# A change to a kernel

A Trainium2 kernel in Tile. Each change is traced through the code before it is run; then its result is given, and at the end why.

## The inputs

From the reference program:

~~~python
D_MODEL = 1024
BATCH = 1
SEQ = 512
DEPTH = 2
D_FF = 2816
PLE_DIM = 256
CONV_WIDTH = 3
CONV_CH = 512
S5_CH = 512
S5_GROUP = 16
S5_GROUPS = S5_CH // S5_GROUP
S5_STATE = 64
AB_IN = 3 * CONV_CH + S5_CH
N_HEADS = 8
HEAD_DIM = 128
N_KV_HEADS = 2
IDX_HEADS = 8
IDX_DIM = 64
TOPK_MAX = 256
Q_BLOCK = 128
C_SIZES = (N_HEADS * HEAD_DIM, N_KV_HEADS * HEAD_DIM, N_KV_HEADS * HEAD_DIM,
           IDX_HEADS * IDX_DIM, IDX_DIM, IDX_HEADS)
C_SPLITS = tuple(int(v) for v in np.cumsum(C_SIZES)[:-1])
C_IN = int(sum(C_SIZES))
ROPE_THETA = 500000.0
ROT_FRAC = 4
LN_EPS = 1e-5
DN_ALPHA = (2 * DEPTH) ** 0.25
DN_BETA = (8 * DEPTH) ** -0.25
N_EVEN = (DEPTH + 1) // 2
N_ODD = DEPTH // 2
kernel_name = 'hybrid_conv_s5_dsa_macaron_deepnorm'
~~~

The reference program's inputs, by name, type and shape:

~~~text
x: float32 [1, 512, 1024]
p: float32 [2, 1, 512, 256]
positions: int32 [1, 512]
ln_g: float32 [2, 3, 1024]
ln_b: float32 [2, 3, 1024]
ffn_w1: float32 [2, 2, 1024, 2816]
ffn_w3: float32 [2, 2, 1024, 2816]
ffn_w2: float32 [2, 2, 2816, 1024]
ple_w_proj: float32 [2, 256, 1024]
ple_w_gate: float32 [2, 1024, 1024]
ab_w_in: float32 [1, 1024, 2048]
ab_w_out: float32 [1, 1024, 1024]
conv_w: float32 [1, 3, 512]
s5_lam_re: float32 [1, 32, 64]
s5_lam_im: float32 [1, 32, 64]
s5_log_dt: float32 [1, 32]
s5_b_re: float32 [1, 32, 64, 16]
s5_b_im: float32 [1, 32, 64, 16]
s5_c_re: float32 [1, 32, 16, 64]
s5_c_im: float32 [1, 32, 16, 64]
s5_d: float32 [1, 512]
s5_w_glu: float32 [1, 512, 512]
s5_b_glu: float32 [1, 512]
c_w_in: float32 [1, 1024, 2120]
c_w_out: float32 [1, 1024, 1024]
~~~

## The kernel

This version passes the check below. Parts that the changes do not touch are left out, as marked.

~~~python
import math
from contextlib import ExitStack
import numpy as np
import concourse.bass as bass
import concourse.tile as tile
from concourse import mybir
from concourse._compat import with_exitstack
F = mybir.dt.float32
R = mybir.dt.float32r
I32 = mybir.dt.int32
AF = mybir.ActivationFunctionType
OP = mybir.AluOpType
P = 128
T = 512
HALF = T // 2
D = 1024
KD = D // P
FF = 2816
NF = FF // P
ALPHA = math.sqrt(2.0)
# ... lines 21 to 27 stand in the diff
FAR = -1.0e30
TOPK = 128
WI_SCALE = 8 ** -0.5 * 64 ** -0.5
QK_SCALE = P ** -0.5
def short_parts(x, n):
    out = []
    for _ in range(n):
        m, e = math.frexp(x)
        part = math.ldexp(math.floor(m * 256), e - 8)
        out.append(part)
        x -= part
# ... lines 39 to 49 stand in the diff
    def _load(self):
        i = self.loaded
        src = self.pieces[i]
        w = src.shape[-1]
        t = self.raw_pool.tile([P, WIDE], F, name="wraw", tag="wraw")
        self.nc.sync.dma_start(t[:, :w], src)
        self.raw[i] = (t, w)
        self.loaded += 1
    def _split(self):
# ... lines 59 to 61 left out
        t, w = self.raw.pop(i)
        hi = self.pool.tile([P, WIDE], R, name="whi", tag="whi")
        lo = self.pool.tile([P, WIDE], R, name="wlo", tag="wlo")
        self.nc.scalar.copy(hi[:, :w], t[:, :w])
        self.lo_engine.tensor_sub(lo[:, :w], t[:, :w], hi[:, :w].bitcast(F))
        self.got[i] = (hi, lo)
        self.split += 1
    def ahead(self):
        while self.loaded < min(self.n, self.freed + self.LOAD):
            self._load()
        while self.split < min(self.n, self.freed + self.SPLIT):
            self._split()
    def take(self):
        i = self.used
        while self.split <= i:
            self._split()
        self.used += 1
        return self.got.pop(i)
    def free(self, n=1):
        for _ in range(n):
            self.freed += 1
            self.ahead()
class Norm:
    def __init__(self, p, ln, h):
        self.p, self.ln, self.h = p, ln, h
        self.fwd, self.bk = {}, {}
        self.st = p.work.tile([P, 2, 2, 6], F, name="lnst")
    def banks(self, q):
        if q not in self.fwd:
            tag = "L" if q == 0 else ("U" if self.h == 0 else "D")
            self.fwd[q] = [self.p.bank(tag) for _ in range(2)]
        return self.fwd[q]
    def transposes(self, js):
        p = self.p
        for q in range(2):
            for j in js:
                t0 = self.h * HALF + q * P
                b = self.banks(q)[j // 4]
                p.nc.tensor.transpose(b[:, (j % 4) * P:(j % 4 + 1) * P], p.u[:, j, t0:t0 + P], p.ident)
# ... lines 101 to 111 stand in the diff
        v.tensor_scalar(y.bitcast(I32), y.bitcast(I32), -1.0, float(0x5F3759DF), op0=OP.mult, op1=OP.add)
        v.tensor_scalar(n, n, -0.5, None, op0=OP.mult)
        for _ in range(3):
            v.tensor_mul(z, y, y)
            v.tensor_mul(z, z, n)
            v.scalar_tensor_tensor(y, z, 1.5, y, op0=OP.add, op1=OP.mult)
        v.scalar_tensor_tensor(m, mv[:, :, 0], -1.0, y, op0=OP.mult, op1=OP.mult)
        self.y, self.m = y, m
        self.tn = [p.work.tile([P, D], F, name="tn", tag="t4") for _ in range(2)]
    def scale(self, c):
        nc = self.p.nc
        for q in range(2):
            o, i = self.tn[q][:, c * T:(c + 1) * T], self.banks(q)[c]
            y, m = self.y[:, q:q + 1], self.m[:, q:q + 1]
            if q == 0:
                nc.scalar.activation(o, i, AF.Identity, bias=m, scale=y)
            else:
# ... lines 129 to 135 stand in the diff
                p.nc.tensor.transpose(b[:, s * HALF + q * P:s * HALF + (q + 1) * P],
                                      self.tn[q][:, (2 * jp + s) * P:(2 * jp + s + 1) * P], p.ident)
    def out(self, jp):
        p, nc = self.p, self.p.nc
        cols = slice(self.h * HALF, (self.h + 1) * HALF)
        xh, xl = p.x
        for s in range(2):
# ... lines 143 to 170 stand in the diff
    def __init__(self, ctx, tc, a):
        self.ctx, self.tc, self.nc, self.a = ctx, tc, tc.nc, a
        nc = self.nc
        ctx.enter_context(tc.manual_schedule())
        self.keep = ctx.enter_context(tc.tile_pool(name="keep", bufs=1))
        self.work = ctx.enter_context(tc.tile_pool(name="work", bufs=2))
# ... lines 177 to 187 stand in the diff
        self.lnw = self.keep.tile([P, 6, 2, KD], F, name="lnw")
        self.bgs = None
        self.pending = None
    def bank(self, tag):
        return self.psum.tile([P, T], F, name=tag, tag=tag, bufs={"U": 4, "D": 2, "L": 2}[tag])
    def pair(self):
        return tuple(self.pairs.tile([P, KD, T], R, name=f"x{s}", tag=f"x{s}") for s in "hl")
    def bg(self, n=1):
        for _ in range(n):
            if self.bgs is not None and next(self.bgs, self) is self:
                self.bgs = None
    def bg_all(self):
        while self.bgs is not None:
            self.bg()
    def mm(self, out, w, x, ks, xs, cols, first=True, last=True):
        (wh, wl), (xh, xl) = w, x
        n = len(ks)
        for i, (k, xk) in enumerate(zip(ks, xs)):
            s = slice(k * P, (k + 1) * P)
            for j, (p, q) in enumerate(((wh, xh), (wh, xl), (wl, xh))):
# ... lines 208 to 213 stand in the diff
        self.mm(b, w, self.x, range(KD), range(KD), slice(0, T))
        self.ws.free()
        return b
    def group(self, done):
        ws = self.ws
        w = [ws.take() for _ in range(4)]
        p = [self.bank("U") for _ in range(4)]
        for h in range(2):
            cols = slice(h * HALF, (h + 1) * HALF)
            for m in range(0, 4, 2):
                for k in range(KD):
                    for q in (m, m + 1):
# ... lines 226 to 234 stand in the diff
        p = [self.bank("U") for _ in range(4)]
        for k in range(KD):
            for q in range(4):
                self.mm(p[q], w[q], self.x, [k], [k], slice(0, T), k == 0, k == KD - 1)
        for m in range(0, 4, 2):
            ws.free(2)
            done(m, p[m:m + 2])
    def split_pair(self, pair, j, src, lo=None):
        nc = self.nc
        hi, low = pair
        nc.scalar.copy(hi[:, j, :], src)
        (lo or nc.gpsimd).tensor_sub(low[:, j, :], src, hi[:, j, :].bitcast(F))
    def begin(self):
        nc, ws = self.nc, self.ws
        self.x = self.pair()
        ws._load()
        for k in range(KD):
            nc.sync.dma_start(self.u[:, k, :], self.a["x"][:, k, :])
            if k in (1, 3, 5):
                ws._load()
        nc.scalar.dma_start(self.lnw, self.a["lnw"])
        io = self.work.tile([P, P], I32, name="io", tag="t4")
        nc.gpsimd.iota(io, pattern=[[1, P]], base=0, channel_multiplier=-1)
        nc.vector.tensor_scalar(self.ident, io, 0.0, None, op0=OP.is_equal)
        ws._split()
        for k in range(KD):
            self.split_pair(self.x, k, self.u[:, k, :], nc.vector if k % 3 else nc.gpsimd)
            if k in (1, 3, 5):
                ws._split()
    def gate(self, pa, pb, g, i):
        nc = self.nc
        t = self.work.tile([P, 2, T], F, name="gt", tag="t4")
        nc.scalar.activation(t[:, 0], pa, AF.Silu)
        nc.vector.scalar_tensor_tensor(t[:, 1], t[:, 0], 0.5, pb, op0=OP.mult, op1=OP.mult)
        self.split_pair(g, i, t[:, 1])
    def ffn(self, ln, bg=0):
        ws = self.ws
        for c, (f0, f1) in enumerate(CHUNKS):
            g = self.pair()
            f = f0
            if c == 0:
                run = self.group if self.pending else self.group_whole
                run(lambda m, b: self.gate(b[0], b[1], g, m // 2))
                self.pending = None
# ... lines 279 to 287 left out
            if c < len(CHUNKS) - 1:
                for j in range(KD):
                    self.down(ws.take(), 0, g, range(n), j, c == 0)
                    ws.free()
                    self.bg(bg)
            else:
                self.bg_all()
                n -= TAIL
                per = KD // n
                for j in range(KD):
                    if j % per == 0:
                        w = ws.take()
                    self.down(w, (j % per) * n, g, range(n), j, False)
                    if j % per == per - 1:
                        ws.free()
                self.tail(g, n, ln)
    def down(self, w, k0, g, fs, j, first):
        d = self.bank("D")
        self.mm(d, w, g, range(k0, k0 + len(fs)), fs, slice(0, T))
        self.add_u(self.u[:, j, :], d, first)
    def add_u(self, u, d, first):
        if first:
            self.nc.vector.scalar_tensor_tensor(u, u, ALPHA, d, op0=OP.mult, op1=OP.add)
        else:
            self.nc.vector.tensor_add(u, u, d)
# ... lines 313 to 318 stand in the diff
            if h == 1:
                self.x = self.pair()
            for jp in range(4):
                d = self.bank("D")
                for s in range(2):
                    o = d[:, s * HALF:(s + 1) * HALF]
# ... lines 325 to 330 stand in the diff
                self.add_u(uu, d.rearrange("p (s t) -> p s t", s=2), False)
                if jp:
# ... lines 333 to 338 stand in the diff
        n, r, e = (pool.tile(shape, F, name=f"ex{s}", tag=f"e{s}") for s in "nre")
        c = pool.tile(shape, F, name="exc", tag="ec")
        v.tensor_scalar(c, x, -150.0, 100.0, op0=OP.max, op1=OP.min)
        v.tensor_scalar(n, c, 1.4426950408889634, ROUND, op0=OP.mult, op1=OP.add)
        yield
        v.tensor_scalar(n, n, ROUND, None, op0=OP.subtract)
        v.scalar_tensor_tensor(r, n, -0.693359375, c, op0=OP.mult, op1=OP.add)
        yield
        v.scalar_tensor_tensor(r, n, 2.12194440e-4, r, op0=OP.mult, op1=OP.add)
        v.tensor_scalar(n, n, -127.0, 128.0, op0=OP.max, op1=OP.min)
        yield
        v.tensor_scalar(n.bitcast(I32), n, 127.0, 8388608.0, op0=OP.add, op1=OP.mult)
        v.tensor_scalar(e, r, 1 / 5040, None, op0=OP.mult)
        yield
        for k in (720, 120, 24, 6, 2, 1):
            v.scalar_tensor_tensor(e, e, 1.0 / k, r, op0=OP.add, op1=OP.mult)
            yield
        v.scalar_tensor_tensor(out, e, 1.0, n, op0=OP.add, op1=OP.mult)
        yield
    def sin_cos(self, pool, sin, cos, x, shape):
        v = self.nc.vector
        n, r, q, s = (pool.tile(shape, F, name=f"sc{s}", tag=f"e{s}") for s in "nrec")
        src = x
        for big in (8192.0, 1.0):
            v.tensor_scalar(n, src, 1 / (math.pi * big), ROUND, op0=OP.mult, op1=OP.add)
# ... lines 364 to 366 left out
            for part in PI_PARTS:
                v.scalar_tensor_tensor(r, n, -part * big, src, op0=OP.mult, op1=OP.add)
                src = r
                yield
        v.tensor_scalar(s, n, 0.5, -0.25, op0=OP.mult, op1=OP.add)
        yield
        v.tensor_scalar(s, s, ROUND, ROUND, op0=OP.add, op1=OP.subtract)
        yield
        v.scalar_tensor_tensor(n, s, -2.0, n, op0=OP.mult, op1=OP.add)
        yield
        v.tensor_scalar(n, n, -2.0, 1.0, op0=OP.mult, op1=OP.add)
# ... lines 378 to 381 left out
        for out, k0 in ((sin, 15), (cos, 14)):
            v.tensor_scalar(out, q, (-1) ** (k0 // 2) / f(k0), None, op0=OP.mult)
            yield
            for k in range(k0 - 2, 1, -2):
                v.scalar_tensor_tensor(out, out, (-1) ** (k // 2) / f(k), q, op0=OP.add, op1=OP.mult)
                yield
        v.scalar_tensor_tensor(sin, sin, 1.0, r, op0=OP.add, op1=OP.mult)
# ... lines 389 to 391 left out
        v.scalar_tensor_tensor(cos, cos, 1.0, n, op0=OP.add, op1=OP.mult)
        yield
    def cmul(self, pool, out, a, b, shape, tag):
        v = self.nc.vector
        t = pool.tile(shape, F, name="cm", tag=tag)
# ... lines 397 to 401 left out
        t = pool.tile(shape, F, name="cm", tag=tag)
# ... lines 403 to 407 left out
    def s5_setup(self, es):
        nc, a = self.nc, self.a
        v = nc.vector
        pool = es.enter_context(self.tc.tile_pool(name="s5set", bufs=1))
        S = [P, 16]
        big = [pool.tile([P, 4096], F, name=f"big{i}", tag=f"big{i}") for i in range(2)]
# ... lines 414 to 418 left out
        t = {k: pool.tile(S, F, name=f"s5{k}") for k in
             ("dt", "mag", "th", "sn", "cs", "ar", "ai", "den", "fr", "fi", "x", "nr")}
# ... lines 421 to 428 left out
        yield from self.sin_cos(pool, t["sn"], t["cs"], t["th"], S)
        v.tensor_mul(t["ar"], t["mag"], t["cs"])
# ... lines 431 to 436 left out
        v.reciprocal(t["den"], t["den"])
        v.tensor_scalar(t["nr"], t["ar"], -1.0, None, op0=OP.add)
        yield
        for out, p, q, op in (("fr", "nr", "ai", OP.add), ("fi", "ai", "nr", OP.subtract)):
# ... lines 441 to 450 left out
        pt = [big[0][:, i * 2048:(i + 1) * 2048].rearrange("p (i k) -> p i k", k=P) for i in range(2)]
        tmp = big[1]
        e = [[pool.tile(S, F, name=f"e{i}{s}") for s in "ri"] for i in range(2)]
        def square(out, x):
# ... lines 455 to 457 left out
            v.scalar_tensor_tensor(out[1], x[0], 2.0, x[1], op0=OP.mult, op1=OP.mult)
        square(e[0], (t["cs"], t["sn"]))
# ... lines 460 to 462 left out
        v.memset(pt[0][:, :, 0:1], 1.0)
        v.memset(pt[1][:, :, 0:1], 0.0)
        cur, m = 1, 1
        while m < P:
            er, ei = (x[:, :, None].to_broadcast([P, 16, m]) for x in e[cur])
            lo = [x[:, :, 0:m] for x in pt]
            up = [x[:, :, m:2 * m] for x in pt]
# ... lines 470 to 487 left out
        packs = self.s5d = [self.dram.tile([P, 3584], F, name=f"s5d{i}") for i in range(4)]
        for f in range(4):
            for i in range(2):
                nc.gpsimd.dma_start(packs[f][:, i * 512:(i + 1) * 512].rearrange("p (q k) -> p q k", k=P),
                                    pt[i][:, 4 * f:4 * f + 4, :])
            yield
        C = [P, 16, 16]
# ... lines 495 to 504 stand in the diff
                rows = slice(64 * half, 64 * half + 64)
                o = dst[rows, :, 16 * half:16 * half + 16]
                if sign is None:
                    v.tensor_copy(o, src[rows])
# ... lines 509 to 532 stand in the diff
        cc = [[pool.tile(C, F, name=f"bb{i}{s}") for s in "ri"] for i in range(2)]
        c0 = [pool.tile([P, 16, 32], F, name=f"c0{s}") for s in "ri"]
        for s in range(2):
            nc.gpsimd.memset(c0[s], 0.0)
            v.tensor_copy(cc[0][s], bc[:, 2 + s])
            yield
        diagonal(c0[0], cc[0][0])
        yield
        diagonal(c0[1], cc[0][1], -1.0)
        yield
        for d in range(4):
            yield from self.cmul(pool, cc[1 - d % 2], ca, cc[d % 2], C, "cm")
            diagonal(CB[:, 0, :, d, :], cc[1 - d % 2][0])
            yield
            diagonal(CB[:, 1, :, d, :], cc[1 - d % 2][1], -1.0)
            yield
        yield
        for f in range(4):
            for r in range(2):
                nc.gpsimd.dma_start(packs[f][:, 2048 + r * 512:2048 + (r + 1) * 512],
                                    CB[:, r, 4 * f:4 * f + 4].rearrange("p i t c -> p (i t c)"))
        KB = big[0][:, :2048].rearrange("p (f d c) -> p f d c", f=4, d=4)
        nc.gpsimd.memset(KB, 0.0)
        yield
        pk = self.bank("L")
        for i in range(16):
# ... lines 559 to 568 stand in the diff
        for q in range(4):
            rows = slice(32 * q, 32 * q + 32)
            nc.scalar.copy(KB[rows, :, :, 32 * q:32 * q + 32],
                           pk[rows].rearrange("p (f d c) -> p f d c", f=4, d=4))
            yield
        for f in range(4):
            nc.gpsimd.dma_start(packs[f][:, 3072:3584], KB[:, f].rearrange("p d c -> p (d c)"))
        yield
    def mixer_ab(self, ln):
        nc, ws, a = self.nc, self.ws, self.a
        v = nc.vector
        es = ExitStack()
        pool = es.enter_context(self.tc.tile_pool(name="ab", bufs=1))
        small = pool.tile([P, 20], F, name="small")
# ... lines 583 to 588 stand in the diff
        def load(f):
            packs[f] = pool.tile([P, 3584], F, name="pack", tag="pack", bufs=2)
            nc.sync.dma_start(packs[f], self.s5d[f])
        load(0)
# ... lines 593 to 625 stand in the diff
                    v.tensor_tensor_scan(x, self.s5r[:, 4 * f + q:4 * f + q + 1].to_broadcast([P, P]), x, 0.0,
                                         op0=OP.mult, op1=OP.add)
            h = pool.tile([P, 2, 4, P + 2], F, name="hz", tag="hz", bufs=2)
            hz[f] = h
            nc.gpsimd.memset(h[:, :, :, 0:1], 0.0)
            t1 = self.work.tile([P, 2, T], F, name="m1", tag="t4")
            t2 = self.work.tile([P, 2, T], F, name="m2", tag="t4")
            v.tensor_mul(t1[:, 0], zz[:, 0], c)
            nc.gpsimd.tensor_mul(t1[:, 1], zz[:, 1], s)
            nc.gpsimd.tensor_mul(t2[:, 0], zz[:, 0], s)
            v.tensor_mul(t2[:, 1], zz[:, 1], c)
            t1, t2 = (t.rearrange("p r (q k) -> p r q k", q=4) for t in (t1, t2))
            v.tensor_sub(h[:, 0, :, 1:P + 1], t1[:, 0], t1[:, 1])
            nc.gpsimd.tensor_add(h[:, 1, :, 1:P + 1], t2[:, 0], t2[:, 1])
        def output(f):
# ... lines 641 to 647 stand in the diff
                                 start=d == 0, stop=False, skip_group_check=True)
            h = hz.pop(f)
            for t in range(4):
                for r in range(2):
                    for q in range(4):
# ... lines 653 to 659 stand in the diff
            self.split_pair(Y, 4 + f, z[:, f])
            if f + 2 < 4:
                load(f + 2)
        conv = {}
        def hc(ct):
            b = self.whole()
            conv[ct] = pool.tile([P, T], F, name="hc")
            nc.scalar.copy(conv[ct], b)
        def gc(ct):
            b = self.whole()
            uu = pool.tile([P, T + 2], F, name="uu")
            vv = pool.tile([P, T], F, name="vv")
            nc.gpsimd.memset(uu[:, 0:2], 0.0)
            v.tensor_mul(uu[:, 2:], conv[ct], b)
            conv[ct] = vv
            v.tensor_scalar(vv, uu[:, 0:T], cw[:, ct, 0:1], None, op0=OP.mult)
            for j in (1, 2):
                v.scalar_tensor_tensor(vv, uu[:, j:j + T], cw[:, ct, j:j + 1], vv, op0=OP.mult, op1=OP.add)
        def gb(ct):
            b = self.whole()
            vv = conv.pop(ct)
# ... lines 681 to 688 left out
        for i in range(2):
            w = ws.take()
            for s in range(2):
                b = self.bank("U")
                self.mm(b, w, Y, range(4 * s, 4 * s + 4), range(4, 8), slice(0, T))
                banks.append(b)
            ws.free()
        for f in range(4):
            t = self.work.tile([P, 2, T], F, name="gl", tag="t4")
            nc.scalar.activation(t[:, 0], banks[f], AF.Sigmoid, bias=bglu[:, f:f + 1])
            v.tensor_mul(t[:, 1], t[:, 0], z[:, f])
            self.split_pair(Y, 4 + f, t[:, 1])
        for j in range(KD):
            if j % 2 == 0:
                w = ws.take()
            self.down(w, (j % 2) * 4, Y, range(4), j, True)
            if j % 2:
                ws.free()
        self.tail(Y, 4, ln)
        es.close()
    def rope_setup(self, pool):
# ... lines 710 to 721 left out
        for i in range(2):
            sin, cos = self.rope[i]
            v.tensor_scalar(ang, pf, cst[:, i:i + 1], None, op0=OP.mult)
            yield
            yield from self.sin_cos(pool, sin, cos, ang, S)
            v.tensor_scalar(sin, sin, cst[:, 2 + i:3 + i], None, op0=OP.mult)
            yield
    def turn(self, x, i):
        nc = self.nc
        sin, cos = self.rope[i]
        rows = slice(0, 32 if i == 0 else P)
        mask = [(r + 16) % 32 if i == 0 else (r ^ 8 if r < 16 else r) for r in range(32)]
        sh = self.work.tile([P, 2, T], F, name="sh", tag="t4")
        nc.vector.stream_shuffle(sh[rows, 0], x[rows], mask)
        nc.vector.tensor_mul(sh[rows, 0], sh[rows, 0], sin[rows])
        nc.gpsimd.tensor_mul(sh[rows, 1], x[rows], cos[rows])
        nc.gpsimd.tensor_add(x[rows], sh[rows, 0], sh[rows, 1])
    def mixer_dsa(self, ln):
        nc, ws = self.nc, self.ws
        v = nc.vector
        es = ExitStack()
        pool = es.enter_context(self.tc.tile_pool(name="dsa", bufs=1))
        qi = pool.tile([P, 4, T], F, name="qi", tag="wide", bufs=2)
        ki = pool.tile([P, T], F, name="ki")
        q = pool.tile([P, 8, T], F, name="q")
        k = pool.tile([P, 2, T], F, name="k")
        vs = pool.tile([P, 4, 2 * P], F, name="vs")
        wi = pool.tile([P, 4, 8], F, name="wi")
        bias = [pool.tile([P, (i + 1) * P], F, name=f"bias{i}") for i in range(4)]
        nc.gpsimd.memset(bias[0], 0.0)
        nc.gpsimd.affine_select(bias[0], bias[0], pattern=[[-1, P]], compare_op=OP.is_ge, fill=FAR,
                                base=0, channel_multiplier=1)
# ... lines 754 to 775 stand in the diff
            sc = bias[i]
            for h in range(8):
                rows = slice(64 * (h % 2), 64 * (h % 2) + 64)
                b = self.bank("DL"[h % 2])
                nc.tensor.matmul(b[:, :n], lhsT=qi[rows, h // 2, i * P:(i + 1) * P], rhs=ki[rows, :n],
                                 start=True, stop=True)
                r = pool.tile([P, T], F, name="relu", bufs=2)
                nc.scalar.activation(r[:, :n], b[:, :n], AF.Relu)
                if h == 0:
                    v.tensor_scalar(sc, r[:, :n], wi[:, i, h:h + 1], None, op0=OP.mult)
                else:
                    v.scalar_tensor_tensor(sc, r[:, :n], wi[:, i, h:h + 1], sc, op0=OP.mult, op1=OP.add)
            nc.gpsimd.affine_select(sc[:, i * P:], sc[:, i * P:], pattern=[[-1, P]], compare_op=OP.is_ge,
                                    fill=NEG, base=0, channel_multiplier=1)
            m8 = pool.tile([P, 8], F, name="m8", bufs=2)
            for _ in range(TOPK // 8):
                v.max(m8, sc)
                v.match_replace(sc, in_to_replace=m8, in_values=sc, imm_value=TAKEN)
            v.tensor_scalar(sc, sc, -3.2e38, FAR, op0=OP.is_gt, op1=OP.mult)
# ... lines 795 to 799 left out
            have(q[:, h], self.whole(), 0)
        choose(3)
        for h in range(4, 8):
            have(q[:, h], self.whole(), 0)
        O = self.pair()
        pr = {}
# ... lines 806 to 825 stand in the diff
                for r in range(4):
                    nc.tensor.transpose(b[:, r * P:(r + 1) * P], pt[:, r, c * P:(c + 1) * P], self.ident)
                tt = pool.tile([P, T], F, name="relu", bufs=2)
                nc.scalar.copy(tt, b)
                nc.tensor.matmul(o, lhsT=vs[:, c, g * P:(g + 1) * P], rhs=tt, start=c == 0, stop=c == i)
            oo = [x[:, 4 * g:4 * g + 4, i * P:(i + 1) * P] for x in O]
            o = o.rearrange("p (r t) -> p r t", r=4)
            nc.scalar.copy(oo[0], o)
            v.tensor_sub(oo[1], o, oo[0].bitcast(F))
        steps = [(i, g) for i in range(4) for g in range(2)]
# ... lines 836 to 842 stand in the diff
            if j % 2 == 0:
                w = ws.take()
            self.down(w, (j % 2) * 4, O, range(4), j, True)
            if j % 2:
                ws.free()
        self.tail(O, 4, ln)
        es.close()
    def embed_load(self, layer, es):
        nc = self.nc
        pool = es.enter_context(self.tc.tile_pool(name=f"ple{layer}", bufs=1))
        pt = pool.tile([P, 2, T], F, name="pt")
        nc.gpsimd.dma_start(pt, self.a["p"][layer])
        pp = tuple(pool.tile([P, 2, T], R, name=f"p{s}") for s in "hl")
        for j in range(2):
            self.split_pair(pp, j, pt[:, j])
        self.pp_in = pp
        self.pp = pool.tile([P, KD, T], F, name="pp")
    def embed(self, last):
        nc, ws = self.nc, self.ws
        v = nc.vector
        for j in range(KD):
            if j % 4 == 0:
                w = ws.take()
            b = self.bank("U")
            self.mm(b, w, self.pp_in, range((j % 4) * 2, (j % 4) * 2 + 2), range(2), slice(0, T))
            if j % 4 == 3:
# ... lines 869 to 874 stand in the diff
            b = self.whole()
            t = self.work.tile([P, 2, T], F, name="pl", tag="t4")
            nc.scalar.activation(t[:, 0], b, AF.Sigmoid)
            v.tensor_mul(t[:, 1], t[:, 0], self.pp[:, j])
            v.tensor_add(self.u[:, j], self.u[:, j], t[:, 1])
            if last:
# ... lines 881 to 884 left out
def tiles_of(w):
    k, m = w.shape
    return list(w.reshape(k // P, P, m // P, P).transpose(2, 1, 0, 3).reshape(m // P, P, k))
def cut_rows(w, k0, k1):
    k, m = w.shape
    n = 8 // (k1 - k0)
    w = w.reshape(k // P, P, m // P, P)[k0:k1].transpose(1, 2, 0, 3)
    return [w[:, j:j + n].reshape(P, 1024) for j in range(0, m // P, n)]
def pieces_ffn(w1, w3, w2):
    out = []
    a = [tiles_of(w) for w in (w1, w3)]
    for c, (f0, f1) in enumerate(CHUNKS):
        for f in range(f0, f1):
            out += [a[0][f], a[1][f]]
        if c < len(CHUNKS) - 1:
            out += cut_rows(w2, f0, f1)
        else:
            out += cut_rows(w2, f0, f1 - TAIL) + cut_rows(w2, f1 - TAIL, f1)
    return out
def pieces_ab(w_in, w_glu, w_out):
    t = tiles_of(w_in)
# ... lines 906 to 909 left out
def pieces_ple(wp, wg):
    return cut_rows(wp, 0, 2) + tiles_of(wg)
def features(x):
    t, d = x.shape
    return np.ascontiguousarray(x.T.reshape(d // P, P, t).transpose(1, 0, 2))
def s5_layout(lam_re, lam_im, log_dt, b_re, b_im, c_re, c_im):
    def states(x):
        return x.reshape(16, P).T
    prm = np.stack([states(lam_re), states(lam_im), states(np.repeat(log_dt[:, None], 64, 1))], 1)
    bc = [x.reshape(16, P, 16).transpose(1, 0, 2) for x in (b_re, b_im)]
# ... lines 920 to 932 stand in the diff
    out = np.zeros((P, 4), np.float32)
    for i, (dim, size) in enumerate(((32, P), (16, 64))):
        half = dim // 2
        inv = (500000.0 ** (-np.arange(0, dim, 2, dtype=np.float32) / dim)).astype(np.float32)
        for at in range(0, P, size):
            out[at:at + dim, i] = np.concatenate([inv, inv])
            out[at:at + half, 2 + i] = -1.0
            out[at + half:at + dim, 2 + i] = 1.0
    return out
@with_exitstack
def trunk(ctx, tc, a):
    p = Program(ctx, tc, a)
# ... lines 945 to 956 left out
    pool = es.enter_context(tc.tile_pool(name="rope", bufs=1))
    p.rope = [[pool.tile([P, T], F, name=f"rope{i}{s}") for s in "sc"] for i in range(2)]
    tmp = ExitStack()
    p.bgs = p.rope_setup(tmp.enter_context(tc.tile_pool(name="ropetmp", bufs=1)))
# ... lines 961 to 968 left out
    es.close()
def device_inputs(z):
    w1, w3, w2 = z["ffn_w1"], z["ffn_w3"], z["ffn_w2"]
    pieces = []
    for i in range(2):
        pieces += pieces_ffn(w1[i, 0], w3[i, 0], w2[i, 0])
# ... lines 975 to 981 stand in the diff
    s5p, s5bc = s5_layout(*(z["s5_" + n][0] for n in ("lam_re", "lam_im", "log_dt", "b_re", "b_im", "c_re", "c_im")))
    small = np.concatenate([columns(z["s5_d"][0]), columns(z["s5_b_glu"][0]),
# ... lines 984 to 1003 stand in the diff
    got = np.asarray(r.results[0]["out"])
    return np.ascontiguousarray(got.transpose(2, 1, 0).reshape(1, T, D))
~~~

## The check

Each version is built for the chip and then run in the instruction-level simulator with its race detector on. The run must end, and the outputs must be finite and agree with the reference within bounds. A version can fail by a data race, a semaphore race, a deadlock, NaN or inf, wrong values, a read of memory that it has not written, or a refusal by the build. The simulator fills memory that was never written with NaN and refuses most reads of bytes that still belong to an earlier tile. Tile gives a tile its slot at its first write; tiles of one tag take their slots in the order in which the code first writes them, while other ready work may be reordered; a deadlock over slots is found when the kernel is built. The race detector takes semaphore waits and drains, with what follows from them, as order. Queue order serves between TensorE's matmuls and transposes, except in the row-tile case below; on another engine it does not order a compute instruction's write after an earlier compute instruction's read, whatever the distance. It also counts as data races, when nothing orders them, two engines on one PSUM bank and 32-partition quadrant, reads included; two matmuls from different row tiles of one tiling mode into one bank and quadrant; and two Pool instructions in which different Q7 cores both read or both write the same 16 partitions, the cores being counted from each operand's start partition. A wait on an engine's compute instruction covers its earlier compute instructions. Most reads of SBUF or PSUM bytes last written under another tensor's name are refused, padding included.

## Change 1, to the kernel above

~~~diff
--- before.py
+++ after.py
@@ -21,7 +21,7 @@
 EPS = 1e-5
 CHUNKS = ((0, 8), (8, 16), (16, 22))
 TAIL = 4
-WIDE = 1056
+WIDE = 1024
 ROUND = 12582912.0
 NEG = -3.0e38
 TAKEN = -3.39e38
@@ -39,11 +39,11 @@
     return out + [float(np.float32(x))]
 PI_PARTS = short_parts(math.pi, 4)
 class Stream:
-    LOAD, SPLIT = 6, 3
+    LOAD, SPLIT = 6, 4
     def __init__(self, nc, ctx, tc, pieces):
         self.nc, self.pieces, self.n = nc, pieces, len(pieces)
-        self.raw_pool = ctx.enter_context(tc.tile_pool(name="wraw", bufs=4))
-        self.pool = ctx.enter_context(tc.tile_pool(name="wsplit", bufs=4))
+        self.raw_pool = ctx.enter_context(tc.tile_pool(name="wraw", bufs=3))
+        self.pool = ctx.enter_context(tc.tile_pool(name="wsplit", bufs=5))
         self.raw, self.got = {}, {}
         self.loaded = self.split = self.used = self.freed = 0
         self.lo_engine = nc.vector
@@ -101,11 +101,13 @@
     def stats(self, c):
         for q in range(2):
             self.p.nc.vector.bn_stats(self.st[:, q, c, :], self.banks(q)[c])
+    def variance(self):
+        p, v = self.p, self.p.nc.vector
+        self.mv = p.work.tile([P, 2, 2], F, name="lnmv")
+        for q in range(2):
+            v.bn_aggr(self.mv[:, q, :], self.st[:, q])
     def rstd(self):
-        p, v = self.p, self.p.nc.vector
-        mv = p.work.tile([P, 2, 2], F, name="lnmv")
-        for q in range(2):
-            v.bn_aggr(mv[:, q, :], self.st[:, q])
+        p, v, mv = self.p, self.p.nc.vector, self.mv
         n, y, z, m = (p.work.tile([P, 2], F, name=f"ln{s}") for s in "nyzm")
         v.tensor_scalar(n, mv[:, :, 1], EPS, None, op0=OP.add)
         v.tensor_scalar(y.bitcast(I32), n.bitcast(I32), 1, None, op0=OP.logical_shift_right)
@@ -129,7 +131,7 @@
                 nc.vector.tensor_scalar(o, i, y, m, op0=OP.mult, op1=OP.add)
     def back(self, jp):
         p = self.p
-        b = p.bank(("U", "L")[jp // 2] if self.h == 0 else ("L", "D")[jp // 2])
+        b = p.bank("U" if self.h == 0 else ("L", "D")[jp // 2])
         self.bk[jp] = b
         for s in range(2):
             for q in range(2):
@@ -143,28 +145,34 @@
             j = 2 * jp + s
             b = self.bk[jp][:, s * HALF:(s + 1) * HALF]
             gam, bet = (p.lnw[:, self.ln, i, j:j + 1] for i in range(2))
-            if s:
+            if jp % 2:
                 nc.scalar.activation(p.u[:, j, cols], b, AF.Identity, bias=bet, scale=gam)
             else:
                 nc.vector.tensor_scalar(p.u[:, j, cols], b, gam, bet, op0=OP.mult, op1=OP.add)
         js = slice(2 * jp, 2 * jp + 2)
         nc.scalar.copy(xh[:, js, cols], p.u[:, js, cols])
-        nc.gpsimd.tensor_sub(xl[:, js, cols], p.u[:, js, cols], xh[:, js, cols].bitcast(F))
+        (nc.gpsimd if jp % 2 else nc.vector).tensor_sub(
+            xl[:, js, cols], p.u[:, js, cols], xh[:, js, cols].bitcast(F))
     def step(self, i):
         if i == 0:
             self.transposes((6, 7))
             self.stats(1)
+            self.variance()
+        elif i == 4:
+            self.back(0)
+            self.back(1)
+        elif i == 5:
+            self.back(2)
+            self.back(3)
+    def after(self, i):
+        if i == 1:
             self.rstd()
             self.scale(0)
             self.scale(1)
         elif i == 4:
-            self.back(0)
-            self.back(1)
             self.out(0)
             self.out(1)
         elif i == 5:
-            self.back(2)
-            self.back(3)
             self.out(2)
             self.out(3)
 class Program:
@@ -177,11 +185,10 @@
         self.psum = ctx.enter_context(tc.tile_pool(name="psum", bufs=1, space=bass.MemoryType.PSUM))
         self.dram = ctx.enter_context(tc.tile_pool(name="dram", bufs=1, space=bass.MemoryType.DRAM))
         self.pairs = ctx.enter_context(tc.tile_pool(name="pairs", bufs=2))
-        wts, wv = a["wts"], a["wv"]
+        wts = a["wts"]
         pieces = [wts[i] for i in range(wts.shape[0])]
-        at = a["wv_at"]
-        if at is not None:
-            pieces = pieces[:at] + [wv[0], wv[1]] + pieces[at:]
+        if a["narrow"] is not None:
+            pieces[a["narrow"]] = pieces[a["narrow"]][:, :64]
         self.ws = Stream(nc, ctx, tc, pieces)
         self.u = self.keep.tile([P, KD, T], F, name="u")
         self.ident = self.keep.tile([P, P], F, name="ident")
@@ -208,6 +215,14 @@
                 self.nc.tensor.matmul(out, lhsT=p[:, s], rhs=q[:, xk, cols],
                                       start=first and i == 0 and j == 0,
                                       stop=last and i == n - 1 and j == 2)
+    def token_major(self, out, w, n, t):
+        per = KD // len(w)
+        for k in range(KD):
+            c = slice((k % per) * n, (k % per + 1) * n)
+            xh, xl = (x[:, k, t * P:(t + 1) * P] for x in self.x)
+            wh, wl = (x[:, c] for x in w[k // per])
+            for j, (x, y) in enumerate(((xh, wh), (xh, wl), (xl, wh))):
+                self.nc.tensor.matmul(out, lhsT=x, rhs=y, start=k == 0 and j == 0, stop=k == KD - 1 and j == 2)
     def whole(self):
         w = self.ws.take()
         b = self.bank("U")
@@ -226,9 +241,11 @@
                         self.mm(p[q][:, cols], w[q], self.x, [k], [k], cols, k == 0, k == KD - 1)
                     if h == 0 and k % 2:
                         self.pending.step(2 * m + k // 2)
+                        self.pending.after(2 * m + k // 2)
                 if h:
                     ws.free(2)
                     done(m, p[m:m + 2])
+            ws.lo_engine = self.nc.vector
     def group_whole(self, done):
         ws = self.ws
         w = [ws.take() for _ in range(4)]
@@ -313,6 +330,7 @@
     def tail(self, g, g0, ln):
         ws, u = self.ws, self.u
         w = [ws.take() for _ in range(4)]
+        ws.lo_engine = self.nc.gpsimd
         lns = [Norm(self, ln, h) for h in range(2)]
         for h in range(2):
             cols = slice(h * HALF, (h + 1) * HALF)
@@ -325,6 +343,8 @@
                     self.mm(o, w[jp], g, range(s * TAIL, (s + 1) * TAIL), range(g0, g0 + TAIL), cols)
                     if h == 1:
                         lns[0].step(2 * jp + s)
+                        if s == 0:
+                            lns[0].after(2 * jp)
                 if h == 1:
                     ws.free()
                 uu = u[:, 2 * jp:2 * jp + 2, cols]
@@ -333,6 +353,8 @@
                     lns[h].transposes((2 * jp - 2, 2 * jp - 1))
                 if jp == 2:
                     lns[h].stats(0)
+                if h == 1:
+                    lns[0].after(2 * jp + 1)
         self.pending = lns[1]
     def exp_of(self, pool, out, x, shape):
         v = self.nc.vector
@@ -495,10 +517,11 @@
         ca = [x[:, :, None].to_broadcast(C) for x in (t["ar"], t["ai"])]
         cf = [x[:, :, None].to_broadcast(C) for x in (t["fr"], t["fi"])]
         bb = [[pool.tile(C, F, name=f"bb{i}{s}") for s in "ri"] for i in range(2)]
-        bd = [[pool.tile([P, 16, 32], F, name=f"bd{i}{s}") for s in "ri"] for i in range(2)]
-        for i in range(2):
-            for s in range(2):
-                nc.gpsimd.memset(bd[i][s], 0.0)
+        b0 = [pool.tile([P, 16, 32], F, name=f"b0{s}") for s in "ri"]
+        for s in range(2):
+            nc.gpsimd.memset(b0[s], 0.0)
+        bd = big[1].rearrange("p (r i t c) -> p r i t c", r=2, i=16, t=4)
+        nc.gpsimd.memset(big[1], 0.0)
         yield
         def diagonal(dst, src, sign=None):
             for half in range(2):
@@ -509,24 +532,26 @@
                 else:
                     v.tensor_scalar(o, src[rows], sign, None, op0=OP.mult)
         yield from self.cmul(pool, bb[0], cf, (bc[:, 0], bc[:, 1]), C, "cm")
-        SB = big[0].rearrange("p (f t r s) -> p f t r s", f=4, t=4, r=2)
+        for s in range(2):
+            diagonal(b0[s], bb[0][s])
+            yield
         for d in range(4):
-            dst = bd[0] if d == 0 else bd[1]
             for s in range(2):
-                diagonal(dst[s], bb[d % 2][s])
-                yield
-            yield
-            for s in range(2):
-                b = self.bank("L")
-                for f in range(4):
-                    nc.tensor.transpose(b[:, f * P:(f + 1) * P],
-                                        dst[s][:, 4 * f:4 * f + 4, :].rearrange("p q c -> p (q c)"), self.ident)
-                nc.scalar.copy(SB[:, :, 3 - d, s, :], b.rearrange("p (f s) -> p f s", f=4))
+                diagonal(bd[:, s, :, 3 - d, :], bb[d % 2][s])
                 yield
             if d < 3:
                 yield from self.cmul(pool, bb[1 - d % 2], ca, bb[d % 2], C, "cm")
+        yield
+        SB = big[0].rearrange("p (f r q s) -> p f r q s", f=4, r=2, q=4)
         for f in range(4):
-            nc.gpsimd.dma_start(packs[f][:, 1024:2048], SB[:, f].rearrange("p t r s -> p (t r s)"))
+            for s in range(2):
+                b = self.bank("L")
+                for q in range(4):
+                    nc.tensor.transpose(b[:, q * P:(q + 1) * P],
+                                        bd[:, s, 4 * f + q].rearrange("p t c -> p (t c)"), self.ident)
+                nc.scalar.copy(SB[:, f, s], b.rearrange("p (q s) -> p q s", q=4))
+                yield
+            nc.gpsimd.dma_start(packs[f][:, 1024:2048], SB[:, f].rearrange("p r q s -> p (r q s)"))
         yield
         CB = big[1].rearrange("p (r i t c) -> p r i t c", r=2, i=16, t=4)
         nc.gpsimd.memset(big[1], 0.0)
@@ -559,10 +584,10 @@
             f, q = divmod(i, 4)
             o = pk[32 * q:32 * q + 32, f * P:(f + 1) * P]
             for r in range(2):
-                nc.tensor.matmul(o[:, 32:], lhsT=bd[0][r][:, i, :], rhs=CB[:, r, i, 0:3, :].rearrange("p t c -> p (t c)"),
+                nc.tensor.matmul(o[:, 32:], lhsT=b0[r][:, i, :], rhs=CB[:, r, i, 0:3, :].rearrange("p t c -> p (t c)"),
                                  start=r == 0, stop=r == 1, tile_position=(0, 32 * q), skip_group_check=True)
             for r in range(2):
-                nc.tensor.matmul(o[:, :32], lhsT=bd[0][r][:, i, :], rhs=c0[r][:, i, :],
+                nc.tensor.matmul(o[:, :32], lhsT=b0[r][:, i, :], rhs=c0[r][:, i, :],
                                  start=r == 0, stop=r == 1, tile_position=(0, 32 * q), skip_group_check=True)
             if q == 3:
                 yield
@@ -583,6 +608,7 @@
         nc.gpsimd.dma_start(small, a["abs"])
         skip, bglu, cw = small[:, 0:4], small[:, 4:8], small[:, 8:20].rearrange("p (c j) -> p c j", j=3)
         us = pool.tile([P, 4, 4, P], F, name="us")
+        ut = {}
         z = pool.tile([P, 4, T], F, name="z")
         Y = self.pair()
         packs = {}
@@ -593,33 +619,36 @@
         load(1)
         def have_u(m, b):
             for i in range(2):
-                nc.scalar.copy(us[:, m + i], b[i].rearrange("p (k t) -> p t k", t=4))
+                f = m + i
+                x = b[i].rearrange("p (k t) -> p t k", t=4)
+                nc.scalar.copy(us[:, f], x)
+                ut[f] = pool.tile([P, 4, P], F, name="ut", bufs=2)
+                for q in range(4):
+                    for t in range(4):
+                        (nc.scalar.copy if t % 2 else nc.vector.tensor_copy)(
+                            ut[f][32 * t:32 * t + 32, q, :], us[32 * q:32 * q + 32, f, t, :])
         self.group(have_u)
         self.pending = None
         hz = {}
         def states(f):
             pk = packs[f]
-            SB = pk[:, 1024:2048].rearrange("p (t r s) -> p t r s", t=4, r=2)
-            b = [self.bank(t) for t in "DLDL"]
+            SB = pk[:, 1024:2048].rearrange("p (r q s) -> p r q s", r=2, q=4)
+            b = [self.bank("D") for _ in range(2)]
+            uu = ut.pop(f)
             for r in range(2):
-                for t in range(4):
-                    for q in range(4):
-                        rows = slice(32 * q, 32 * q + 32)
-                        nc.tensor.matmul(b[q][:, r * P:(r + 1) * P], lhsT=SB[rows, t, r, :],
-                                         rhs=us[rows, f, t, :], start=t == 0, stop=t == 3)
-            cs = pk[:, 0:1024].rearrange("p (r q k) -> p r q k", r=2, q=4)
+                for q in range(4):
+                    nc.tensor.matmul(b[r][:, q * P:(q + 1) * P], lhsT=SB[:, r, q, :], rhs=uu[:, q, :],
+                                     start=True, stop=True)
             c, s = pk[:, 0:512], pk[:, 512:1024]
-            t1 = self.work.tile([P, 4, 2, P], F, name="m1", tag="t4")
-            t2 = self.work.tile([P, 4, 2, P], F, name="m2", tag="t4")
+            t1 = self.work.tile([P, 2, T], F, name="m1", tag="t4")
+            t2 = self.work.tile([P, 2, T], F, name="m2", tag="t4")
             zz = pool.tile([P, 2, T], F, name="zz")
-            for q in range(4):
-                x = b[q][:, :2 * P].rearrange("p (r k) -> p r k", r=2)
-                v.tensor_mul(t1[:, q], x, cs[:, :, q, :])
-                v.tensor_mul(t2[:, q, 0], x[:, 1], cs[:, 0, q, :])
-                v.tensor_mul(t2[:, q, 1], x[:, 0], cs[:, 1, q, :])
-            zq = zz.rearrange("p r (q k) -> p r q k", q=4)
-            nc.gpsimd.tensor_add(zq[:, 0], t1[:, :, 0], t1[:, :, 1])
-            nc.gpsimd.tensor_sub(zq[:, 1], t2[:, :, 0], t2[:, :, 1])
+            v.tensor_mul(t1[:, 0], b[0], c)
+            v.tensor_mul(t1[:, 1], b[1], s)
+            nc.gpsimd.tensor_add(zz[:, 0], t1[:, 0], t1[:, 1])
+            v.tensor_mul(t2[:, 0], b[1], c)
+            v.tensor_mul(t2[:, 1], b[0], s)
+            nc.gpsimd.tensor_sub(zz[:, 1], t2[:, 0], t2[:, 1])
             for r in range(2):
                 for q in range(4):
                     x = zz[:, r, q * P:(q + 1) * P]
@@ -641,7 +670,7 @@
             pk = packs.pop(f)
             CB = pk[:, 2048:3072].rearrange("p (r i t c) -> p r i t c", r=2, i=4, t=4)
             KB = pk[:, 3072:3584].rearrange("p (d c) -> p d c", d=4)
-            b = self.bank("U")
+            b = self.bank("L")
             u = us[:, f].rearrange("p t k -> p (t k)")
             for d in range(4):
                 nc.tensor.matmul(b[:, d * P:], lhsT=KB[:, d, :], rhs=u[:, :(4 - d) * P],
@@ -653,7 +682,7 @@
                         nc.tensor.matmul(b[32 * q:32 * q + 32, t * P:(t + 1) * P], lhsT=CB[:, r, q, t, :],
                                          rhs=h[:, r, q, 0:P], start=False,
                                          stop=t == 3 and r == 1, tile_position=(0, 32 * q), skip_group_check=True)
-            y = pool.tile([P, T], F, name="y")
+            y = self.work.tile([P, T], F, name="y", tag="t4")
             v.scalar_tensor_tensor(y, u, skip[:, f:f + 1], b, op0=OP.mult, op1=OP.add)
             nc.scalar.activation(z[:, f].rearrange("p (k t) -> p t k", t=4), y.rearrange("p (t k) -> p t k", t=4),
                                  AF.Gelu_apprx_tanh)
@@ -754,22 +783,26 @@
         def have(dst, b, i):
             nc.scalar.copy(dst, b)
             self.turn(dst, i)
+        w = [None]
+        def weigh(ts):
+            if w[0] is None:
+                w[0] = ws.take()
+            for t in ts:
+                b = self.bank("L")
+                self.token_major(b[:, :8], w, 8, t)
+                nc.scalar.activation(wi[:, t], b[:, :8], AF.Copy, scale=WI_SCALE)
+        weigh((0, 1))
         self.group(lambda m, b: [have(qi[:, m + i], b[i], 1) for i in range(2)])
         self.pending = None
+        weigh((2, 3))
+        ws.free()
         have(ki, self.whole(), 1)
         ws.lo_engine = nc.gpsimd
-        w = [ws.take() for _ in range(2)]
+        w2 = [ws.take() for _ in range(2)]
         for t in range(4):
             b = self.bank("U")
-            for kk in range(KD):
-                c = slice((kk % 4) * 264, (kk % 4 + 1) * 264)
-                xh, xl = (x[:, kk, t * P:(t + 1) * P] for x in self.x)
-                wh, wl = (x[:, c] for x in w[kk // 4])
-                for j, (x, y) in enumerate(((xh, wh), (xh, wl), (xl, wh))):
-                    nc.tensor.matmul(b[:, :264], lhsT=x, rhs=y, start=kk == 0 and j == 0,
-                                     stop=kk == KD - 1 and j == 2)
+            self.token_major(b[:, :256], w2, 256, t)
             nc.scalar.copy(vs[:, t], b[:, :256])
-            nc.scalar.activation(wi[:, t], b[:, 256:264], AF.Copy, scale=WI_SCALE)
         ws.free(2)
         def choose(i):
             n = (i + 1) * P
@@ -806,20 +839,26 @@
         def scores(i, g):
             n = (i + 1) * P
             pt = pool.tile([P, 4, T], F, name="pt", tag="wide", bufs=2)
-            pr[i, g] = pt
+            m, s = (pool.tile([P, 4], F, name=x, bufs=2) for x in ("mx", "sm"))
+            pr[i, g] = pt, s
             for r in range(4):
                 b = self.bank("U")
                 nc.tensor.matmul(b[:, :n], lhsT=q[:, 4 * g + r, i * P:(i + 1) * P], rhs=k[:, g, :n],
                                  start=True, stop=True)
-                m, s = (pool.tile([P, 1], F, name=x, bufs=4) for x in ("mx", "sm"))
+                v.tensor_tensor_reduce(pt[:, r, :n], b[:, :n], bias[i], 1.0, FAR, op0=OP.add, op1=OP.max,
+                                       accum_out=m[:, r:r + 1])
+            v.tensor_scalar(m, m, -QK_SCALE, None, op0=OP.mult)
+            for r in range(4):
                 x = pt[:, r, :n]
-                v.tensor_tensor_reduce(x, b[:, :n], bias[i], 1.0, FAR, op0=OP.add, op1=OP.max, accum_out=m)
-                v.tensor_scalar(m, m, -QK_SCALE, None, op0=OP.mult)
-                nc.scalar.activation(x, x, AF.Exp, bias=m, scale=QK_SCALE, accum_out=s)
-                v.reciprocal(s, s)
-                v.tensor_scalar(x, x, s, None, op0=OP.mult)
+                nc.scalar.activation(x, x, AF.Exp, bias=m[:, r:r + 1], scale=QK_SCALE, accum_out=s[:, r:r + 1])
+        def normal(i, g):
+            pt, s = pr[i, g]
+            v.reciprocal(s, s)
+            for r in range(4):
+                x = pt[:, r, :(i + 1) * P]
+                v.tensor_scalar(x, x, s[:, r:r + 1], None, op0=OP.mult)
         def values(i, g):
-            pt = pr.pop((i, g))
+            pt, _ = pr.pop((i, g))
             o = self.bank("D")
             for c in range(i + 1):
                 b = self.bank("L")
@@ -836,7 +875,9 @@
         for n, s in enumerate(steps):
             scores(*s)
             if n:
+                normal(*steps[n - 1])
                 values(*steps[n - 1])
+        normal(*steps[-1])
         values(*steps[-1])
         ws.lo_engine = v
         for j in range(KD):
@@ -869,6 +910,7 @@
                 ws.free()
             self.pending.step(j)
             nc.scalar.copy(self.pp[:, j], b)
+            self.pending.after(j)
         self.pending = None
         new = None if last else self.pair()
         for j in range(KD):
@@ -920,13 +962,15 @@
     bc += [x.transpose(0, 2, 1).reshape(16, P, 16).transpose(1, 0, 2) for x in (c_re, c_im)]
     return np.ascontiguousarray(prm), np.ascontiguousarray(np.stack(bc, 1))
 def pieces_dsa(w_in, w_out):
-    ki = w_in[:, 1536 + 512:1536 + 576]
-    out = tiles_of(w_in[:, 1536:2048]) + tiles_of(np.concatenate([ki, ki], 1))
+    ki = w_in[:, 2048:2112]
+    def rows(w):
+        return w.reshape(-1, P, w.shape[1]).transpose(1, 0, 2).reshape(P, -1)
+    wi = np.zeros((P, WIDE), np.float32)
+    wi[:, :64] = rows(w_in[:, 2112:2120])
+    out = [wi] + tiles_of(w_in[:, 1536:2048]) + tiles_of(np.concatenate([ki, ki], 1))
+    out += [rows(w_in[:512, 1280:1536]), rows(w_in[512:, 1280:1536])]
     out += tiles_of(w_in[:, 1024:1280]) + tiles_of(w_in[:, :1024])
     return out + cut_rows(w_out, 0, 4) + cut_rows(w_out, 4, 8)
-def values_dsa(w_in):
-    w = np.concatenate([w_in[:, 1280:1536], w_in[:, 2112:2120]], 1)
-    return np.ascontiguousarray(w.reshape(2, 4, P, 264).transpose(0, 2, 1, 3).reshape(2, P, WIDE))
 def columns(x):
     return x.reshape(-1, P).T
 def rope_constants():
@@ -975,7 +1019,7 @@
         if i == 0:
             pieces += pieces_ab(z["ab_w_in"][0], z["s5_w_glu"][0], z["ab_w_out"][0])
         else:
-            at = len(pieces) + 5
+            narrow = len(pieces)
             pieces += pieces_dsa(z["c_w_in"][0], z["c_w_out"][0])
         pieces += pieces_ffn(w1[i, 1], w3[i, 1], w2[i, 1])
         pieces += pieces_ple(z["ple_w_proj"][i], z["ple_w_gate"][i])
@@ -984,20 +1028,20 @@
                             z["conv_w"][0].reshape(3, 4, P).transpose(2, 1, 0).reshape(P, 12)], 1)
     lnw = np.stack([z["ln_g"].reshape(6, KD, P), z["ln_b"].reshape(6, KD, P)], 1).transpose(3, 0, 1, 2)
     c = np.ascontiguousarray
-    return at, {
-        "wts": np.stack(pieces), "wv": values_dsa(z["c_w_in"][0]), "x": features(z["x"][0]),
+    return narrow, {
+        "wts": np.stack(pieces), "x": features(z["x"][0]),
         "p": np.stack([features(z["p"][i, 0]) for i in range(2)]), "pos": c(z["positions"][0].astype(np.int32)),
         "lnw": c(lnw), "abs": c(small), "s5p": s5p, "s5bc": s5bc, "ropec": rope_constants(),
     }
 def kernel(**inputs):
     import concourse.bacc as bacc
     from concourse.bass_utils import run_bass_kernel_spmd
-    at, arrays = device_inputs({k: np.asarray(v) for k, v in inputs.items()})
+    narrow, arrays = device_inputs({k: np.asarray(v) for k, v in inputs.items()})
     nc = bacc.Bacc("TRN2", target_bir_lowering=False, num_devices=1)
     a = {n: nc.dram_tensor(n, x.shape, mybir.dt.from_np(x.dtype), kind="ExternalInput").ap()
          for n, x in arrays.items()}
     a["out"] = nc.dram_tensor("out", (P, KD, T), F, kind="ExternalOutput").ap()
-    a["wv_at"] = at
+    a["narrow"] = narrow
     with tile.TileContext(nc) as tc:
         trunk(tc, a)
     r = run_bass_kernel_spmd(nc, [arrays], core_ids=[0])
~~~

### Trace

1. The hunks in order.
- Constants: `WIDE` 1056 to 1024.
- `Stream`: `SPLIT` 3 to 4, `wraw` slots 4 to 3, `wsplit` slots 4 to 5.
- `Norm`: `variance` split from `rstd`; `back` for h=0 uses tag U only; `out` changes engines; `step` is divided into `step` and `after`.
- `Program`: `wv` goes, and one piece is narrowed to 64 columns.
- New `token_major`; callers of `after`; `lo_engine` is switched in `tail` and `group`.
- `s5_setup`: `b0`, `bd` in `big[1]`, a new `SB` layout.
- `mixer_ab`: `ut` (2 slots), states in two D banks, output in L, `y` in tag t4.
- `mixer_dsa`: `weigh`, w2, `mx`/`sm` as [P,4], `normal`.
- `embed`: `after`. Host: piece layout.

2. `Stream`. `ahead` loads to freed+6 before it splits from freed+3 to freed+4, so three raw tiles are outstanding, against 3 slots. `begin` issues four loads (one, then k = 1, 3, 5) before `ws._split()`. Does the fourth load block its own release? It waits for split 0, which needs load 0 only, and that is earlier on the sync queue. The split runs on ScalarE and VectorE and needs no later DMA. No cycle. Space changes from 4·4224·3 = 50688 to 3·4096 + 10·4096 = 53248 bytes, +2560 per partition. In `ab`, `ut` adds 4096 and `y` gives back 2048. The total cannot be formed from the printed lines.

3. `Norm`. `self.mv` is written in `variance` (step 0) and read in `rstd` (after 1), so the writer comes first. In `tail`, `after(1)` for `lns[0]` comes at the end of jp=0, `after(4)` inside jp=2 and `after(5)` at its end. The four `back` tiles of h=0 take four U slots. The two U tiles in `fwd[1]` are read last by `scale` at after(1), earlier in the code, so the slots come free. The `tensor_sub` of `out`, on GpSimd or VectorE, reads only SBUF `u` and `xh`, which is legal.

4. `s5_setup`. `bd[:, s, :, 3 - d, :]` puts tap d at t=3-d; the transpose of `bd[:, s, 4f+q]` gives rows 32t+c. `ut` places `us[32q.., f, t]` at rows 32t of column block q. The contraction over (t, c) agrees with the four accumulated matmuls removed. `big[1]` is memset before `bd` and again before `CB`, under one tile name; each is ordered by the tile's dependencies. The K matmuls read `b0[r]`, which `diagonal(b0[s], bb[0][s])` filled.

5. `mixer_ab`. `ut` has two slots and `have_u` writes four tiles. `ut[2]` waits for `ut[0]`, released by the matmuls of `states(0)`, called after the group. The ScalarE copies of `ut[2]` block that queue, and `us[3]` stands behind them. Can `states(0)` run? It needs `ut[0]`, a pack and two D banks; the D banks held by the Norm were released in after(1) and after(5), earlier on ScalarE and VectorE. So it can run if TensorE reaches it. Lines 681 to 688, apparently containing the call order, are left out, so this point rests on an unseen line and is not counted.

6. `states` and `output`. `b[r]` is 512 fp32, one bank, written by single full matmuls. VectorE multiplies each with SBUF `c` or `s`: one PSUM input, as the Trainium skill's page "PSUM — Partial Sum Buffer" requires. GpSimd touches only SBUF tiles, t1, t2 and `zz` among them. `y` in tag t4 follows `m1`/`m2`, whose last readers come earlier. This closes.

7. Host and narrow piece. `rows(w_in[:, 2112:2120])` is 8·8 = 64 columns, in the order k, then column. `token_major` with one piece has per=8, n=8, last slice 56:64, within the 64 columns loaded and split. For w2, per=4, n=256, last slice 768:1024. Both fit. The order wi, 4 qi, ki, 2 v matches the takes.

8. `weigh((0, 1))` before `self.group`. It reads `self.x` for tokens 0 to 255, the half finished by `lns[0]`, so the data is right. Its bank is `b = self.bank("L")`, with two L slots. Who holds L then? `self.pending` is `lns[1]`. In `tail` at h=1, `lns[h].transposes((2 * jp - 2, 2 * jp - 1))` runs for jp = 1, 2, 3:
- jp=1, j=0,1: `banks(0)[0]`, first write of the first L tile;
- jp=2, j=2,3: the same bank;
- jp=3, j=4,5: `banks(0)[1]`, first write of the second L tile.
For q=0 the tag is "L" whatever h is. So both L slots are held when `tail` ends.

9. When are they released? The last readers are `scale(0)` and `scale(1)`, now in `after(1)`. They need `rstd`, `variance`, `stats(1)` and `transposes((6, 7))` of step 0. For this pending Norm those are called only inside `self.group(...)`, which `mixer_dsa` calls after `weigh((0, 1))`.

10. The cycle, with instructions. The first `token_major` matmul of weigh needs an L slot. The slot needs `scale`; `scale` needs the transposes of j=6,7; these stand on TensorE behind the weigh matmul. The queue cannot pass it if the written order is kept. The kernel enters `tc.manual_schedule()`, which points to each engine keeping the written order.

11. Could the cycle be broken? If the scheduler moved the group's matmuls and the j=6,7 transposes in front of weigh, `scale` could free L; a tag's write order alone does not forbid that, as the transposes write existing tiles. Step 2's late release differs: there the releasing work is on other engines. Here the release needs work behind the blocked matmul on the same engine. `weigh((2, 3))` follows `after(1)` and `after(5)` and has no such trouble.

12. Other dsa points. After weigh holds one split pair, the group takes four more: five live pairs in five slots. The first two frees at h=1 split to freed+4, leaving live the narrow pair, two of the group and one new: four. `scores` fills columns r of `m` and `s` before use; `normal` takes reciprocals after all four `accum_out` writes and runs before `values`. `pt` has two slots, released by `values` of the step before last. These close.

13. Weighing. No fault in values, races or unwritten reads was found. The serious one is the L tag at `weigh((0, 1))`: both slots belong to the pending Norm, whose completion is issued later on the blocked engine. The `ut` wait in step 5 would fail the same way, but its order is not visible. The remaining way to pass is the reordering of step 11. The forecast is a deadlock over slots, found when the kernel is built.

Verdict before the run: it deadlocks (chance of passing: 20 in 100).

### Result

The version deadlocked.

~~~text
DeadlockException: Deadlock detected!
Tile wraw_3487 (needed by I-3488, InstDMACopy from kernel.py::55) is waiting for a slot of tag 'wraw' (without tag= or offset=, a tile's tag is its name) of pool 'wraw' (bufs=3); all of that tag's slots are held by wraw_3344, wraw_3350, wraw_3417.
Tile ut_3375 (needed by I-3377, InstTensorCopy from kernel.py::628) is waiting for a slot of tag 'ut' (without tag= or offset=, a tile's tag is its name) of pool 'ab' (bufs=2); all of that tag's slots are held by ut_3279, ut_3357.
Tile D_3500 (needed by I-3502, InstMatmult from kernel.py::640) is waiting for a slot of tag 'D' (without tag= or offset=, a tile's tag is its name) of pool 'psum' (bufs=2); all of that tag's slots are held by D_3425, D_3426.
If the tiles on a line above must be live at the same time, raise bufs= for their tag or give some of them another tag.
  line 1045, in kernel: with tile.TileContext(nc) as tc:
~~~

## Trying a fix

The message leaves ut_3375 without a slot, held by ut_3279 and ut_3357, and D_3500 of a `states` matmul behind D_3425 and D_3426. `have_u` writes four `ut` tiles into two slots; by the number spacing the waiting tile is likely `ut[3]`. Its slot needs the matmuls of `states(1)`; those need D banks released by the VectorE products of `states(0)`, which stand behind the `ut[3]` copies on VectorE. wraw_3487 follows. `bufs=2` set it off. A repair must hold all four without waiting. Extra slots cost 2048 bytes each in a nearly full scope; `z[:, f]` has the same 512 columns and is idle until `output(f)`. The same slip stands at `weigh((0, 1))`: steps 8 to 10 found both L banks held by the pending Norm. Tag U is free there.

~~~diff
--- before.py
+++ after.py
@@ -623,5 +623,5 @@
                 x = b[i].rearrange("p (k t) -> p t k", t=4)
                 nc.scalar.copy(us[:, f], x)
-                ut[f] = pool.tile([P, 4, P], F, name="ut", bufs=2)
+                ut[f] = z[:, f].rearrange("p (q k) -> p q k", q=4)
                 for q in range(4):
                     for t in range(4):
@@ -789,5 +789,5 @@
                 w[0] = ws.take()
             for t in ts:
-                b = self.bank("L")
+                b = self.bank("U")
                 self.token_major(b[:, :8], w, 8, t)
                 nc.scalar.activation(wi[:, t], b[:, :8], AF.Copy, scale=WI_SCALE)
~~~

The copies of `have_u` no longer wait for a slot, so VectorE reaches the products of `states(0)` and the D banks come free. `states(f)` reads `z[:, f]` before `output(f)` overwrites it, an order Tile keeps within one tile. The `ab` pool shrinks by 4096 bytes. The U banks of `weigh` are released by ScalarE before the group needs them. Unseen call order, the space total and faults later in the kernel remain the risk; a pass is likelier than not. Chance of passing: 75 in 100.

The patched version passed the check.

The run confirms that with both edits the build ends and the check passes; it was not run on a chip. It does not test the `weigh` edit alone. The patch cures the slot cycle and keeps the transposed layout, giving up only a separate buffer for it. "A repair must hold all four without waiting" is too strong: three `ut` slots would likely do, if the space allows. "nearly full scope" rests partly on left-out lines.

## Why change 1 failed

The deciding rule comes from the code and the message: where each engine keeps the written order, as under `tc.manual_schedule()`, a write that must wait for a slot must not stand, on one engine, ahead of work that the release of that slot needs. All four `ut` writes are issued inside the group, before any call of `states`. The earlier kernel had no `ut` tiles; its `states` read `us` directly.

By the code the same rule holds for tag L at `weigh((0, 1))`. The earlier kernel computed `wi` after the group, in a U bank.

On a chip. The build stops while the instructions are being ordered, so no program exists and nothing reaches a chip.

The trace in hindsight. It reached the outcome by a wrong cause: steps 8 to 11 blame tag L at `weigh((0, 1))`, which the message does not name.

Step 5 came closest, but says "this point rests on an unseen line". For `ut[2]` it does, but the deadlock needs no unseen line: `def states(f)` follows `self.group(have_u)`, so all four `ut` writes precede any call. It tested only `ut[2]` against `states(0)`; the failing pair is the last `ut` tile and `states(1)`, held by two D slots.

Step 13's "its order is not visible" is false for the same reason.

The L cycle was never reached, since the build stopped in `mixer_ab`. By the code it looks real: both L tiles of the pending Norm are freed only inside the later group. The patched version does not have it, as `weigh` takes "U".

To carry over. When a tag gets fewer slots than the tiles written in one loop, follow the last tile, not only the first that must wait, and check whether the work that frees its slot depends on instructions queued behind its own write.
